# A change to a kernel

A Trainium2 kernel in raw Bass. Each change is traced through the code before it is run; then its result is given, and at the end why.

## The inputs

From the reference program:

~~~python
D_MODEL = 1024
BATCH = 1
SEQ = 1024
DEPTH = 1
GRID_W = 64
CTX_LEN = 256
N_HEADS = 8
N_KV_HEADS = 2
HEAD_DIM = 64
GROUP = N_HEADS // N_KV_HEADS
ATTN_W = N_HEADS * HEAD_DIM
KV_W = N_KV_HEADS * HEAD_DIM
WINDOW = 128
BLOCK = 128
HYENA_W = D_MODEL // 2
HYENA_ORDER = 2
FILTER_BANDS = 16
FILTER_EMB = 1 + 2 * FILTER_BANDS
FILTER_HIDDEN = 64
DECAY_TARGET = 1e-2
FAST_DECAY_PCT = 0.3
SLOW_DECAY_PCT = 1.5
ROPE_BASE = 10000.0
AXIS_ROT = HEAD_DIM // 2
N_EXPERTS = 16
EC_CAPACITY = 2
D_FF = 2048
N_BRANCHES = 2
EPS = 1e-6
NEG = -1e30
OFF_Q = 3 * HYENA_W
OFF_K = OFF_Q + ATTN_W
OFF_V = OFF_K + KV_W
OFF_G = OFF_V + KV_W
IN_W = OFF_G + N_BRANCHES * D_MODEL
kernel_name = 'hybrid_hyena_swa_ec_dit_layer'
~~~

The reference program's inputs, by name, type and shape:

~~~text
x: float32 [1, 1024, 1024]
c: float32 [1, 1024]
ctx: float32 [1, 256, 1024]
c_ctx: float32 [1024]
ada_w: float32 [1, 1024, 6144]
ada_b: float32 [1, 6144]
norm1: float32 [1, 1024]
norm2: float32 [1, 1024]
w_in: float32 [1, 1024, 4352]
conv_w: float32 [1, 3, 1536]
conv_b: float32 [1, 1536]
filt_w1: float32 [1, 33, 64]
filt_b1: float32 [1, 64]
filt_w2: float32 [1, 64, 64]
filt_b2: float32 [1, 64]
filt_w3: float32 [1, 64, 64]
filt_b3: float32 [1, 64]
filt_freq: float32 [1, 64]
filt_out: float32 [1, 64, 2048]
hyena_bias: float32 [1, 2, 512]
q_norm: float32 [1, 64]
k_norm: float32 [1, 64]
attn_sink: float32 [1, 8]
w_branch_a: float32 [1, 512, 1024]
w_branch_b: float32 [1, 512, 1024]
w_out: float32 [1, 1024, 1024]
router: float32 [1, 1024, 16]
w_gate: float32 [1, 16, 1024, 2048]
w_up: float32 [1, 16, 1024, 2048]
w_down: float32 [1, 16, 2048, 1024]
~~~

## The kernel

This version passes the check below. Parts that the changes do not touch are left out, as marked.

~~~python
from contextlib import ExitStack
import numpy as np
import concourse.bass as bass
from concourse import mybir
P = 128
D = 1024
L = 1024
LC = 256
KD = D // P
NT = L // P
NTC = LC // P
NTA = NT + NTC
# ... lines 13 to 15 left out
HC = HY // 2
# ... lines 17 to 21 left out
HD = 64
# ... lines 23 to 25 left out
NE = 16
# ... lines 27 to 40 left out
NG = NH + NKV
# ... lines 42 to 50 left out
AX = mybir.AxisListType.X
# ... lines 52 to 60 left out
RAW, PARTS = 12, 4
# ... lines 62 to 70 left out
def shape_constants():
# ... lines 72 to 76 left out
    lo, hi = np.log(1e-2) / 1.5, np.log(1e-2) / 0.3
# ... lines 78 to 102 left out
def build(nc, A, out):
    root = ExitStack()
    with root:
        taken = []
        def sem(name):
            taken.append(nc.alloc_semaphore(name=name))
            return taken[-1]
# ... lines 110 to 114 left out
            def sb(name, shape, dt=F32):
                return stack.enter_context(nc.sbuf_tensor(name, shape, dt))
# ... lines 117 to 120 left out
        sb, _ = scope(root)
# ... lines 122 to 126 left out
        g["ident"] = sb("ident", [P, P])
# ... lines 128 to 130 left out
        g["A2"] = sb("A2", [P, KD])
        g["mod"] = sb("mod", [P, 48, 2])
        g["g1row"] = sb("g1row", [P, D])
# ... lines 134 to 136 left out
        with ExitStack() as s12:
# ... lines 138 to 147 left out
            g["tf"] = right.enter_context(nc.sbuf_tensor("dft_in", [P, 10, FC, LQ], F32, side="right"))
# ... lines 149 to 154 left out
        with ExitStack() as s:
# ... lines 156 to 169 left out
            g["ring"] = root.enter_context(nc.sbuf_tensor("ring", [P, RAW, 2048], F32, side="right"))
# ... lines 171 to 181 left out
def front(g):
    nc, sem, A = g["nc"], g["sem"], g["A"]
    ident, ones, cols1, cols2, mod = g["ident"], g["ones"], g["cols1"], g["cols2"], g["mod"]
# ... lines 185 to 202 left out
    with ExitStack() as s:
        sb, ps = g["scope"](s)
        sig = sb("sig", [P, 2 * KD])
        ss, rt, r0, tt = (sb(n, [P, NTA]) for n in ("ss", "rt", "r0", "tt"))
        scale = sb("mod_scale", [P, KD, 2])
        ssq, root, rstd, tmp = (sb(n, [P, NTA, NG]) for n in ("ssq", "q_root", "rstd", "q_tmp"))
        w = sb("w_raw", [P, 2, KD, UW])
        w_hi, w_lo = [sb("w_hi0", [P, KD, UW], F32R)], [sb("w_lo0", [P, KD, UW], F32R)]
        with ExitStack() as below:
# ... lines 212 to 221 left out
            xn = sbb("xn", [P, NG, HD])
# ... lines 223 to 225 left out
        junk = sb("junk", [P, D])[:]
# ... lines 227 to 255 left out
        ss_ready, root_ready, norm_step, xn_ready = sem("ss_ready"), sem("root_ready"), sem("norm_step"), sem("xn_ready")
# ... lines 257 to 264 left out
        small_in, sq_ready, ssq_ready = sem("small_in"), sem("sq_ready"), sem("ssq_ready")
# ... lines 266 to 271 left out
        GATES = QKV_UNITS + HY_UNITS
        ROWS_AT = UNITS - 2
        def ada_parts(u):
            parts = (u,) if u < GATES else (2 * u - GATES, 2 * u - GATES + 1)
            return [m for m in parts if m < ADA]
        with nc.Block() as block:
# ... lines 278 to 350 left out
            def _(act):
# ... lines 352 to 393 left out
                def square(t):
                    act.wait_ge(x_in[t // 2], 16)
                    if t:
                        act.wait_ge(ss_ready, t)
                    act.activation(junk, x[:, t, :], ACT.Square, accum_out=ss[:, t:t + 1]).then_inc(ss_ready, 1)
# ... lines 399 to 403 left out
                act.activation(rt[:, 0:NT], ss[:, 0:NT], ACT.Sqrt).then_inc(root_ready, 1)
                high_part(0)
                act.wait_ge(mod_ready, 4)
                for i, (h, k) in enumerate(GROUPS):
# ... lines 408 to 418 left out
                    act.activation(h_hi[:, k, a:a + n], hf[:, i % 3, :n], ACT.Copy).then_inc(hi_ready, 1)
# ... lines 420 to 424 left out
                    if i == 10:
                        act.wait_ge(norm_step, 7)
                        act.activation(rt[:, NT:], ss[:, NT:], ACT.Sqrt).then_inc(root_ready, 1)
# ... lines 428 to 434 left out
                for i in range(EARLY, len(groups)):
# ... lines 436 to 442 left out
                    if u == QKV_UNITS + 1 and i == first[u]:
                        act.wait_ge(q_step, 1)
                        act.activation(root[:], ssq[:], ACT.Sqrt).then_inc(q_root, 1)
                    evacuate(i)
            @block.vector
            def _(dve):
# ... lines 449 to 481 left out
                def norm_tokens(a, b):
                    for t in range(a, b):
                        dve.tensor_scalar(x[:, t, :], x[:, t, :], r0[:, t:t + 1], None, ALU.mult).then_inc(xn_ready, 1)
# ... lines 485 to 489 left out
                def mean_squares(a, b):
                    dve.wait_ge(ss_ready, b)
                    dve.tensor_scalar(ss[:, a:b], ss[:, a:b], 1.0 / D, EPS, ALU.mult, ALU.add).then_inc(norm_step, 1)
# ... lines 493 to 498 left out
                for v in range(2):
                    dve.tensor_tensor(mod[:, 0:16, v], p_mod[:, v:32:2], cols1[:, 0:16], ALU.add).then_inc(mod_ready, 1)
# ... lines 501 to 546 left out
                def head_squares(i):
# ... lines 548 to 552 left out
                    dve.tensor_tensor(sq[:, 0:w_], src, src, ALU.mult).then_inc(sq_ready, 1)
                    dve.wait_ge(sq_ready, i + 1)
# ... lines 555 to 557 left out
                def norm_heads(i):
# ... lines 559 to 568 left out
                    dve.tensor_tensor(xn[:, NH:], x[:, NH:], r_[:, NH:], ALU.mult).then_inc(rope_step, 1)
                    rope_steps += 1
                    dve.wait_ge(rope_step, rope_steps)
                    if i >= NT:
                        dve.tensor_tensor(x[:, NH:], xn[:, NH:], wrow[:, NH:], ALU.mult).then_inc(qn_ready, 1)
                        return
                    dve.tensor_tensor(xn[:], xn[:], wrow[:], ALU.mult).then_inc(rope_step, 1)
# ... lines 576 to 587 left out
                def gate_rows():
                    dve.wait_ge(sums_done, ADA)
                    dve.tensor_tensor(mod[:, 16:48, 0], p_mod[:, 0:32], cols1[:, 16:48], ALU.add).then_inc(mod2_ready, 1)
                    dve.wait_ge(mod2_ready, 1)
                    dve.scalar_tensor_tensor(out=g["A2"][:], in0=mod[:, 32:40, 0], scalar=1.0, in1=cols1[:, 56:64],
                                             op0=ALU.add, op1=ALU.mult).then_inc(mod2_ready, 1)
# ... lines 594 to 654 left out
            def _(pe):
# ... lines 656 to 661 left out
                def project(i):
# ... lines 663 to 669 left out
                    hi, lo = w_hi[u % 2], w_lo[u % 2]
# ... lines 671 to 702 left out
                pe.transpose(p_rows[:, 80:136], rows2[:], ident[0:56, 0:56]).then_inc(rows_t, 1)
# ... lines 704 to 729 left out
                for i, (h, k) in enumerate(GROUPS):
# ... lines 731 to 733 left out
                    pe.wait_ge(xn_ready, tiles[-1] + 1)
# ... lines 735 to 746 left out
def inverse_root(dve, act_root, step, at, v, root, r, tmp, roots=1):
    dve.wait_ge(act_root, roots)
    dve.reciprocal(r, root).then_inc(step, 1)
    dve.wait_ge(step, at + 1)
    dve.tensor_tensor(tmp, r, r, ALU.mult).then_inc(step, 1)
    dve.wait_ge(step, at + 2)
    dve.tensor_tensor(tmp, tmp, v, ALU.mult).then_inc(step, 1)
    dve.wait_ge(step, at + 3)
    dve.tensor_scalar(tmp, tmp, -0.5, 1.5, ALU.mult, ALU.add).then_inc(step, 1)
    dve.wait_ge(step, at + 4)
    dve.tensor_tensor(r, r, tmp, ALU.mult).then_inc(step, 1)
    dve.wait_ge(step, at + 5)
def attention(g):
    nc, sem, A = g["nc"], g["sem"], g["A"]
    ident, qkv = g["ident"], g["qkv"]
    U = NT * NH
    SC = HD ** -0.5
    with ExitStack() as s:
        sb, ps = g["scope"](s)
# ... lines 766 to 772 left out
        mx, nm, rs = (sb(n, [P, U]) for n in ("mx", "nm", "rs"))
# ... lines 774 to 787 left out
        s_done, max_ready, shift_ready, exp_ready = sem("s_done"), sem("max_ready"), sem("shift_ready"), sem("exp_ready")
# ... lines 789 to 809 left out
        with nc.Block() as block:
# ... lines 811 to 847 left out
            def _(act):
# ... lines 849 to 856 left out
                def k_high(job, src):
                    a, b = KEYS[job]
                    act.wait_ge(qk_turned, job)
# ... lines 860 to 862 left out
                def k_beside(job):
                    a, b = KEYS[job]
                    act.wait_ge(qk_hi, job)
# ... lines 866 to 882 left out
                def output_copy(n):
# ... lines 884 to 886 left out
                    act.activation(o_raw[:], values_bank(n)[:], ACT.Copy).then_inc(o_copied, 1)
                for u in range(U):
                    n, h = divmod(u, NH)
                    a = first_column(n)
                    act.wait_ge(shift_ready, u + 1)
# ... lines 892 to 894 left out
                    act.activation(probs[:, u % 3, 0:768 - a], p_s[:, u % 2, a:768], ACT.Exp, bias=nm[:, u:u + 1],
                                   scale=SC, accum_out=rs[:, u:u + 1]).then_inc(exp_ready, 1)
# ... lines 897 to 911 left out
            def _(dve):
# ... lines 913 to 919 left out
                def k_low(job, src):
                    a, b = KEYS[job]
                    dve.wait_ge(qk_hi, job)
# ... lines 923 to 926 left out
                def shift(u):
# ... lines 928 to 930 left out
                    dve.reduce_max(mx[:, u:u + 1], p_s[:, u % 2, first_column(n):768], AX).then_inc(max_ready, 1)
                    dve.wait_ge(max_ready, u + 1)
                    dve.tensor_scalar(nm[:, u:u + 1], mx[:, u:u + 1], -SC, sinks[:, j, kv:kv + 1], ALU.mult, ALU.min)\
                       .then_inc(shift_ready, 1)
# ... lines 935 to 943 left out
                def sink_difference(n):
                    if n >= 2:
                        dve.wait_ge(es_ready, n - 1)
                    dve.wait_ge(shift_ready, NH * (n + 1))
                    dve.tensor_tensor(es0[:, n % 2], nm[:, NH * n:NH * n + NH], sinks[:].rearrange("p j k -> p (j k)"),
                                      ALU.subtract).then_inc(es0_ready, 1)
                def denominators(n):
# ... lines 951 to 954 left out
                    dve.tensor_tensor(r[:, n % 2], rs[:, NH * n:NH * n + NH], es[:, n % 2], ALU.add).then_inc(r_step, 1)
                    dve.wait_ge(r_step, 2 * n + 1)
                    dve.reciprocal(r[:, n % 2], r[:, n % 2]).then_inc(r_step, 1)
# ... lines 958 to 1001 left out
            def _(pe):
# ... lines 1003 to 1069 left out
                def turn_r(n):
# ... lines 1071 to 1074 left out
                    pe.transpose(p_q[0:NH, 0:P], r[:, n % 2], ident[:]).then_inc(r_turned, 1)
# ... lines 1076 to 1120 left out
        mm = pe.matmul(out, table[:, h, P * c:P * c + P], x[:, h], start=first and h == 0, stop=last and h == FC - 1)
    return mm
def spectra(g, KS, ti):
    nc, sem, A = g["nc"], g["sem"], g["A"]
    hid, fpm, decay, tf, ya = g["hid"], g["fpm"], g["decay"], g["tf"], g["ya"]
    SETS = 2 * ORD
    with ExitStack() as s:
        sb, ps = g["scope"](s)
# ... lines 1129 to 1131 left out
        half = sb("k_half", [P, 2, 2, 2, HC])
        pj = ps("p_k", [P, 4, 2, 512])
        bias_in = [sem(f"bias_in{i}") for i in range(2)]
        v_in = sem("v_in")
        job, freed = sem("k_job"), sem("k_freed")
# ... lines 1137 to 1145 left out
        with nc.Block() as block:
# ... lines 1147 to 1162 left out
            def _(pe):
                def filters(i):
                    o, ch = i // 2, HC * (i % 2)
                    for q in range(2):
# ... lines 1167 to 1169 left out
                        for h in range(FC):
                            at = 2 * P * q + P * h
                            for half_ in range(2):
# ... lines 1173 to 1175 left out
                                if h == FC - 1:
                                    mm.then_inc(job, 1)
                def spectrum(i):
                    pe.wait_ge(pm_ready, 4 * (i + 1))
                    p, m = ([pm_at(i)[:, FC * q:FC * q + FC, z] for q in range(4)] for z in range(2))
                    for c in range(FC):
# ... lines 1182 to 1187 left out
                        class_sum(pe, b[:, 1, 1], tf[:, 1], m[0], c).then_inc(job, 1)
# ... lines 1189 to 1198 left out
                        class_sum(pe, b[:, 1, 1], tf[:, 8], m[3], c, first=False).then_inc(job, 1)
# ... lines 1200 to 1206 left out
            def _(act):
                for i in range(SETS):
                    for c in range(FC):
                        k, n = FC * i + c, spectrum_job(i, c, 0)
                        act.wait_ge(job, n + 1)
# ... lines 1212 to 1216 left out
            def _(dve):
                def filters(i):
                    ch = HC * (i % 2)
                    if i >= 2:
                        dve.wait_ge(job, spectrum_job(i - 2, FC - 1, 1) + 1)
                    for q in Q:
                        n = filter_job(i, q)
                        out = pm_at(i)[:, FC * q:FC * q + FC]
                        dve.wait_ge(job, n + 1)
                        ins = dve.tensor_tensor(out, pj[:, n % 4].rearrange("p h (z n) -> p h z n", z=2),
                                                decay[:, FC * q:FC * q + FC, ch:ch + HC].unsqueeze(2)
                                                .broadcast_to([P, FC, 2, HC]), ALU.mult).then_inc(freed, 1)
# ... lines 1229 to 1242 left out
                def spectrum(i):
                    for c in range(FC):
# ... lines 1245 to 1250 left out
                        dve.tensor_tensor(half[:, k % 2, 0], cp[:, k % 2], other, ALU.add).then_inc(half_ready, 1)
                        dve.tensor_tensor(half[:, k % 2, 1], cp[:, k % 2], other, ALU.subtract).then_inc(freed, 1)
# ... lines 1253 to 1255 left out
                        dve.wait_ge(job, n + 1)
                        odd = pj[:, n % 4].rearrange("p a (z n) -> p a z n", z=2)
                        k4 = KS[:, i, c].rearrange("p z (a b) n -> p b a z n", b=2)
                        dve.tensor_tensor(k4[:, 0], half[:, k % 2], odd, ALU.add).then_inc(ks_ready, 1)
                        dve.tensor_tensor(k4[:, 1], half[:, k % 2], odd, ALU.subtract).then_inc(freed, 1)
# ... lines 1261 to 1268 left out
def convolve(g, KS, ti):
    nc, sem, A = g["nc"], g["sem"], g["A"]
    ident, ya, tf = g["ident"], g["ya"], g["tf"]
    SETS = 2 * ORD
    N = SETS * FC
    with ExitStack() as s:
        sb, ps = g["scope"](s)
# ... lines 1276 to 1284 left out
        pj = ps("p_j", [P, 2, 512])
# ... lines 1286 to 1292 left out
        step, spec_ready = sem("wave_step"), sem("spec_ready")
# ... lines 1294 to 1297 left out
        def first_bank(kind, i):
            return 4 * through_banks.index((kind, i))
        with nc.Block() as block:
# ... lines 1301 to 1332 left out
            def _(pe):
                def turn(i):
                    if i >= 2:
                        pe.wait_ge(gated, 2 * (i - 1))
                    for par in range(2):
                        for q2 in range(2):
# ... lines 1339 to 1341 left out
                            for h in range(FC):
                                for j in range(2):
                                    at = 4 * P * h + 2 * q2 + par
                                    to = HC * h + P * j
                                    mm = pe.transpose(pj[:, n % 2, to:to + P],
                                                      ya[:, 2 * (i % 2) + j, at:at + 4 * P - 3:4], ident[:])
                            mm.then_inc(filled, 1)
                def forward(k):
                    i, c = divmod(k, FC)
                    for odd in range(2):
                        for bank in range(2):
# ... lines 1353 to 1357 left out
                            for z in range(2):
                                q = 2 * bank + 1 if odd else 2 * (bank ^ z)
                                mm = class_sum(pe, pj[:, n % 2, HC * z:HC * z + HC], tf[:, 2 * q + z],
# ... lines 1361 to 1413 left out
            def _(act):
                def turned(i):
                    for par in range(2):
                        for q2 in range(2):
                            n = first_bank("turn", i) + 2 * par + q2
                            act.wait_ge(filled, n + 1)
                            act.activation(ut[:, i % 2, par, q2].rearrange("p h n -> p (h n)"), pj[:, n % 2], ACT.Copy)\
                               .then_inc(emptied, 1)
                def transformed(k):
                    for odd in range(2):
                        for bank in range(2):
# ... lines 1425 to 1428 left out
                            act.activation(cp[:, odd, bank], pj[:, n % 2], ACT.Copy).then_inc(emptied, 1)
                def branch(j):
# ... lines 1431 to 1433 left out
                    act.activation(staged[:], p_b[:, j % 2], ACT.Copy).then_inc(branch_read, 1)
                    act.wait_ge(branch_read, j + 1)
                    act.dma_start(g["mb_dram"][P * j:P * j + P, :], staged[:]).then_inc(branch_stored, 16)
                turned(0)
                transformed(0)
                transformed(1)
                turned(1)
# ... lines 1441 to 1446 left out
                turned(2)
# ... lines 1448 to 1450 left out
                turned(3)
# ... lines 1452 to 1458 left out
            def _(dve):
                half = wa[:].rearrange("p o (a z) n -> p o a z n", z=2)
                uv = wb[:].rearrange("p u (g z) n -> p u g z n", z=2)
                steps = 0
                def spectral(k):
# ... lines 1464 to 1466 left out
                    for odd in range(2):
                        dve.wait_ge(emptied, first_bank("forward", k) + 2 * odd + 2)
                        one, other = (cp[:, odd, bank].rearrange("p (z n) -> p z n", z=2) for bank in range(2))
                        dve.tensor_tensor(half[:, odd, 0], one, other, ALU.add).then_inc(step, 1)
                        if odd:
                            dve.tensor_tensor(half[:, 1, 1, 1], one[:, 0], other[:, 0], ALU.subtract).then_inc(step, 1)
                            dve.tensor_tensor(half[:, 1, 1, 0], one[:, 1], other[:, 1], ALU.subtract).then_inc(x_read, 1)
                        else:
                            dve.tensor_tensor(half[:, 0, 1], one, other, ALU.subtract).then_inc(x_read, 1)
                    steps += 3
                    dve.wait_ge(step, steps)
# ... lines 1478 to 1481 left out
                    dve.tensor_tensor(x4[:, 0], half[:, 0], half[:, 1], ALU.add).then_inc(step, 1)
                    dve.tensor_tensor(x4[:, 1], half[:, 0], half[:, 1], ALU.subtract).then_inc(step, 1)
                    steps += 2
                    dve.wait_ge(step, steps)
                    dve.tensor_tensor(wa[:], wb[:], KS[:, i, c], ALU.mult).then_inc(step, 1)
                    dve.wait_ge(step, steps + 1)
                    dve.tensor_tensor(wb[:, 0], wb[:, 0], KI, ALU.mult).then_inc(step, 1)
                    dve.tensor_tensor(wa[:, 0], wa[:, 0], wa[:, 1], ALU.subtract).then_inc(step, 1)
                    dve.tensor_tensor(wb[:, 1], wb[:, 1], KR, ALU.mult).then_inc(step, 1)
                    dve.wait_ge(step, steps + 4)
                    dve.tensor_tensor(wa[:, 1], wb[:, 0], wb[:, 1], ALU.add).then_inc(step, 1)
                    steps += 5
                    dve.wait_ge(step, steps)
                    y = wa[:].rearrange("p z (g h) n -> p h g z n", h=2)
                    dve.tensor_tensor(uv[:, 0], y[:, 0], y[:, 1], ALU.add).then_inc(step, 1)
                    dve.tensor_tensor(uv[:, 1, 0], y[:, 0, 0], y[:, 1, 0], ALU.subtract).then_inc(step, 1)
                    dve.tensor_tensor(uv[:, 1, 1, 1], y[:, 0, 1, 0], y[:, 1, 1, 0], ALU.subtract).then_inc(step, 1)
                    dve.tensor_tensor(uv[:, 1, 1, 0], y[:, 0, 1, 1], y[:, 1, 1, 1], ALU.subtract).then_inc(step, 1)
                    steps += 4
                    dve.wait_ge(step, steps)
# ... lines 1502 to 1519 left out
def merge(g):
    nc, sem, A = g["nc"], g["sem"], g["A"]
    ident, mod, A2, ring = g["ident"], g["mod"], g["A2"], g["ring"]
    ya, yb, wa, wb = g["ya"], g["yb"], g["wa"], g["wb"]
    mT_hi, mT_lo, wo_hi, wo_lo = g["mT_hi"], g["mT_lo"], g["wo_hi"], g["wo_lo"]
    wo = ring[:, 0:4].rearrange("p s n -> p (s n)").rearrange("p (k n) -> p k n", n=D)
    XB = 2
    with ExitStack() as s:
        sb, ps = g["scope"](s)
        sb("merge_inputs", [P, 3, NCH, D])
        x_new = sb("x_new", [P, XB, D])
        step = sb("m_step", [P, D])
        mb = step[:].rearrange("p (b n) -> p b n", b=2)
        xn = sb("x_normed", [P, 2, D])
        gates = xn[:].rearrange("p b (v n) -> p b v n", v=2)
        h2 = sb("h2", [P, 2, KD, P])
# ... lines 1536 to 1542 stand in the diff
        pj = ps("p_m", [P, 4, 2, 512])
        o_in, r_in = sem("wo_in"), sem("router_in")
        gates_in = [sem(f"gates_in{i}") for i in range(2)]
        mb_in = [sem(f"mb_in{i}") for i in range(2)]
        xr_in = [sem(f"xr_in{i}") for i in range(XB)]
        job, read = sem("m_job"), sem("m_read")
        mul, mt_ready, mt_hi, mt_lo = sem("m_mul"), sem("mt_ready"), sem("mt_hi"), sem("mt_lo")
        wo_high, wo_low = sem("wo_hi_ready"), sem("wo_lo_ready")
# ... lines 1551 to 1556 stand in the diff
        x_stored = [sem(f"x_stored{i}") for i in range(XB)]
        xn_stored = [sem(f"xn_stored{i}") for i in range(2)]
        M = 2 * KD
        NO = KD
        jobs = [("m", i) for i in range(M)]
        for t in range(NT - 1):
            jobs.append(("o", t))
            if t >= 2:
# ... lines 1565 to 1575 stand in the diff
                for i in range(M):
                    if i >= 2:
                        sp.wait_ge(mt_ready, i - 1)
                    h, j = divmod(i, KD)
                    sp.dma_start(gates[:, i % 2], g["gate_dram"][:, half(h)]
                                 .rearrange("(v c p) t -> c p v t", v=2, p=P)[j]).then_inc(gates_in[i % 2], 16)
                    if h == 0:
                        sp.dma_start(mb[:, i % 2], g["mb_dram"][P * j:P * j + P, :]).then_inc(mb_in[i % 2], 16)
                    if i == 1:
                        sp.dma_start(wo, A["w_out"][0].rearrange("(c p) n -> p c n", p=P)).then_inc(o_in, 16)
                        sp.dma_start(router[:], A["router"][0].rearrange("(c p) n -> p c n", p=P)).then_inc(r_in, 16)
                for t in range(NT):
# ... lines 1588 to 1604 stand in the diff
                for i in range(XB):
                    sp.wait_ge(x_stored[i], 16 * len(range(i, NT, XB)))
            @block.tensor
            def _(pe):
                def project(t, n):
                    if t % 4 == 0 and n == 0:
                        pe.wait_ge(mt_lo, KD * (t // 4 + 1))
# ... lines 1612 to 1618 stand in the diff
                                   wo_hi[:, k, half(n)], wo_lo[:, k, half(n)], k == 0, k == KD - 1)
                    return mm
                pe.wait_ge(g["merge_in"], 48)
                for kind, t in jobs:
                    if kind == "m":
                        h, j = divmod(t, KD)
                        if t >= 4:
                            pe.wait_ge(read, t - 3)
                        for br, (w, y) in enumerate(((wa, ya), (wb, yb))[:h + 1]):
                            for c in range(NCH):
                                mm = pe.matmul(pj[:, t % 4, br], w[:, c, P * j:P * j + P], y[:, c, half(h)],
                                               start=c == 0, stop=c == NCH - 1)
                    elif kind == "o":
                        if t == 0:
                            project(0, 0)
                            project(1, 0)
                        elif 2 <= t < NT - 1:
                            project(t, 0)
# ... lines 1637 to 1660 stand in the diff
            @block.scalar
            def _(act):
                def out_high(k, n):
                    act.activation(wo_hi[:, k, half(n)], wo[:, k, half(n)], ACT.Copy).then_inc(wo_high, 1)
                for i in range(M):
                    h, j = divmod(i, KD)
                    if i >= KD:
                        act.wait_ge(o_in, 16)
                        act.wait_ge(job, KD)
                        out_high(i - KD, 0)
                    act.wait_ge(mt_ready, i + 1)
                    act.activation(mT_hi[:, j, half(h)], ta[:, i % 2], ACT.Copy).then_inc(mt_hi, 1)
# ... lines 1673 to 1689 stand in the diff
            def _(pool):
                pool.memset(aff[:], 0.0).then_inc(aff_zero, 1)
            @block.vector
            def _(dve):
                def out_low(k, n):
                    dve.wait_ge(wo_high, NO * n + k + 1)
                    dve.tensor_tensor(wo_lo[:, k, half(n)], wo[:, k, half(n)], wo_hi[:, k, half(n)].bitcast(F32),
                                      ALU.subtract).then_inc(wo_low, 1)
                def gated(i):
                    b = pj[:, i % 4]
                    dve.wait_ge(job, i + 1)
                    dve.wait_ge(gates_in[i % 2], 16 * (i // 2 + 1))
                    if i >= 2:
                        dve.wait_ge(mt_lo, i - 1)
# ... lines 1704 to 1709 left out
                    dve.tensor_tensor(tb[:, i % 2], gates[:, i % 2, 1], second, ALU.mult).then_inc(read, 1)
                    dve.wait_ge(mul, i + 1)
                    dve.wait_ge(read, i + 1)
                    dve.tensor_tensor(ta[:, i % 2], ta[:, i % 2], tb[:, i % 2], ALU.add).then_inc(mt_ready, 1)
                def merged_low(i):
                    h, j = divmod(i, KD)
                    dve.wait_ge(mt_hi, i + 1)
                    dve.tensor_tensor(mT_lo[:, j, half(h)], ta[:, i % 2], mT_hi[:, j, half(h)].bitcast(F32), ALU.subtract)\
                       .then_inc(mt_lo, 1)
                for i in range(M):
                    if i >= KD + 4:
                        for k in range(2):
                            dve.wait_ge(job, KD + 4)
                            out_low(2 * (i - KD - 4) + k, 0)
                    gated(i)
# ... lines 1725 to 1780 stand in the diff
    if i < GU:
        c, q = divmod(i, 2 * HU)
        w = g["A"]["w_gate"] if q < HU else g["A"]["w_up"]
        rows, columns = slice(256 * (q % HU), 256 * (q % HU) + 256), slice(D * c, D * c + D)
    else:
        j = i - GU
        w, rows, columns = g["A"]["w_down"], slice(256 * j, 256 * j + 256), slice(0, D)
    src = w[0][bass.ds(e, 1), rows, columns].rearrange("e (k p) n -> p (e k) n", p=P)
    sp.dma_start(g["ring"][:, i % RAW].rearrange("p (k n) -> p k n", k=2), src).then_inc(g["raw_in"][i % RAW], 16)
def experts(g):
    nc, sem, A = g["nc"], g["sem"], g["A"]
    aff = g["affT"]
    ident, A2, mod, g2row = g["ident"], g["A2"], g["mod"], g["g2row"]
    idx, gate, ring, raw_in = g["idx"], g["gate"], g["ring"], g["raw_in"]
    with ExitStack() as s:
        sb, ps = g["scope"](s)
# ... lines 1797 to 1800 left out
        with ExitStack() as below:
# ... lines 1802 to 1806 left out
            later, apart = sbb("later", [P, NE]), sbb("apart", [P, NE])
        a_hi, a_lo = sb("a_hi", [P, FF // P, P], F32R), sb("a_lo", [P, FF // P, P], F32R)
        xe, yo = g["g1row"], g["late"]
# ... lines 1810 to 1818 left out
        as_float, turned, kept = sem("as_float"), sem("turned"), sem("kept")
# ... lines 1820 to 1826 left out
        def each_expert(eng, body, first=True, last=True):
            body(0, True, False)
            with eng.Fori(1, NE - 1) as e:
                body(e, False, False)
            body(NE - 1, False, True)
        with nc.Block() as block:
# ... lines 1833 to 1842 left out
            def _(pool):
# ... lines 1844 to 1858 left out
                halves = g["out"][0].rearrange("t (h n) -> (t h) n", h=2)
                def body(e, first, last):
# ... lines 1861 to 1868 left out
                    add(halves, yo[:, 0:512], 0)
                    pool.wait_ge(yo_ready, e + 2)
                    add(halves, yo[:, 512:D], 1)
                gather(0)
                each_expert(pool, body)
                pool.wait_ge(added, 16 * NE + 16)
            @block.scalar
            def _(act):
                def high_part(e, i, before=None):
# ... lines 1878 to 1880 left out
                    act.activation(r_hi[:, i % PARTS], ring[:, i % RAW], ACT.Copy).then_inc(hi_ready, 1)
                def turn_x(e, q, n, bank):
                    act.wait_ge(turn, n + 1)
                    for k in range(4):
                        ins = act.activation(xf[:, q, k, :], p_t[:, bank, P * k:P * k + P], ACT.Identity,
                                             bias=mod[:, 24 + 4 * q + k, 0:1], scale=A2[:, 4 * q + k:4 * q + k + 1])
                    ins.then_inc(turn_f, 1)
                    act.wait_ge(turn_f, 2 * e + q + 1)
                    act.activation(x_hi[:, 4 * q:4 * q + 4, :], xf[:, q], ACT.Copy).then_inc(turn_hi, 1)
                def body(e, first, last):
                    for i in range(EU):
# ... lines 1892 to 1899 left out
                        if i in TURN_AT:
# ... lines 1901 to 1906 left out
                            act.activation(a_hi[:, 4 * q:4 * q + 4, :].rearrange("p k m -> p (k m)"), p_t[:, q % 2],
                                           ACT.Copy).then_inc(turn_hi, 1)
# ... lines 1909 to 1914 left out
            def _(dve):
# ... lines 1916 to 1927 left out
                def body(e, first, last):
                    for i in range(EU):
# ... lines 1930 to 1958 left out
                        if i == EU - 1:
                            dve.wait_ge(gate_ready, e + 1)
                            for h in range(2) if last else (slice(0, D),):
                                half = slice(512 * h, 512 * h + 512) if last else h
                                dve.wait_ge(unit_done, EU * e + EU - 1 + h if last else EU * e + EU)
                                dve.scalar_tensor_tensor(out=yo[:, half], in0=p_y[:, half], scalar=gate_e[:, 0:1],
                                                         in1=g2row[:, half], op0=ALU.mult, op1=ALU.mult)\
                                   .then_inc(yo_ready, 1)
                for r in range(CAP // 8):
                    at = slice(8 * r, 8 * r + 8)
# ... lines 1969 to 1977 left out
                dve.wait_ge(turned, 1)
                dve.tensor_copy(lists[:], p_c[:, 0].rearrange("p (v n) -> p v n", v=2)[:, :, 0:AFF]).then_inc(lists_ready, 1)
                dve.wait_ge(mirrored, 1)
                first = [lists[:, v, 0:NE] for v in range(2)]
                second = [p_c[:, 1, NE * v:NE * v + NE] for v in range(2)]
# ... lines 1983 to 1999 left out
            def _(pe):
                def turn_x(e, q, n, bank):
# ... lines 2002 to 2005 left out
                    for k in range(4):
                        mm = pe.transpose(p_t[:, bank, P * k:P * k + P], xe[:, P * (4 * q + k):P * (4 * q + k) + P],
                                          ident[:])
                    mm.then_inc(turn, 1)
                def turn_a(e, q, n):
                    pe.wait_ge(au_ready, FH2 * e + q // 2 + 1)
                    pe.wait_ge(turn_lo, n - 1)
                    for k in range(4):
                        mm = pe.transpose(p_t[:, q % 2, P * k:P * k + P], au[:, q % 2, P * k:P * k + P], ident[:])
                    mm.then_inc(turn, 1)
                def body(e, first, last):
                    for i in range(EU):
                        pe.wait_ge(lo_ready, EU * e + i + 1)
                        hi, lo = r_hi[:, i % PARTS], r_lo[:, i % PARTS]
                        if i < GU:
# ... lines 2021 to 2028 left out
                            for k in range(2):
                                kk = 2 * (q % HU) + k
                                for h in range(2):
                                    at = slice(D * k + 512 * h, D * k + 512 * h + 512)
# ... lines 2033 to 2066 left out
                pe.transpose(p_c[:, 0, 256:256 + AFF], idx_f[:], ident[0:AFF, 0:AFF]).then_inc(turned, 1)
# ... lines 2068 to 2093 left out
~~~

## The check

Each version is built for the chip and then run in the instruction-level simulator with its race detector on. The run must end, and the outputs must be finite and agree with the reference within bounds. A version can fail by a data race, a semaphore race, a deadlock, NaN or inf, wrong values, a read of memory that it has not written, or a refusal by the build. The simulator fills memory that was never written with NaN and refuses most reads of bytes that still belong to an earlier tile.

## Change 1, to the kernel above

~~~diff
--- before.py
+++ after.py
@@ -1536,7 +1536,9 @@
         ta, tb = (h2[:, i].rearrange("p k n -> p (k n)").rearrange("p (b n) -> p b n", b=2) for i in range(2))
         junk = g["late"]
         ss, rt, rs, tmp = (sb(n, [P, NT]) for n in ("ss2", "rt2", "rs2", "tmp2"))
+        parts = sb("ss2_parts", [P, 2, NT])
         router = sb("router_w", [P, KD, NE])
+        scaled, shift = sb("router_scaled", [P, KD, NE]), sb("router_shift", [P, NE])
         lg, ex = sb("lg", [P, NT, NE]), sb("ex", [P, NT, NE])
         aff = sb("aff", [P, NT // 2, AFF])
         mxl, sm = sb("mxl", [P, NT]), sb("sml", [P, NT])
@@ -1551,6 +1553,7 @@
         xnew_ready, sq_ready = sem("xnew_ready"), sem("sq2_ready")
         v_step, rt_ready, xn_ready = sem("v2_step"), sem("rt2_ready"), sem("xn2_ready")
         h_ready = sem("h2_ready")
+        scaled_ready, shift_ready, lg_ready = sem("router_scaled"), sem("router_shift"), sem("lg_ready")
         sm_step, exp_done = sem("sm_step"), sem("ex_ready")
         aff_zero = sem("aff_zero")
         aff_t = sem("aff_t")
@@ -1565,11 +1568,14 @@
                 jobs.append(("l", t - 2))
             if t >= 1:
                 jobs.append(("h", t - 1))
-        jobs += [("p", NT - 1), ("h", NT - 2), ("o", NT - 1), ("l", NT - 3), ("l", NT - 2), ("h", NT - 1), ("l", NT - 1)]
+        jobs += [("p", NT - 1), ("h", NT - 2), ("l", NT - 3), ("o", NT - 1), ("h", NT - 1), ("l", NT - 2), ("i", NT - 1),
+                 ("l", NT - 1)]
         n_job = {j: i + 1 for i, j in enumerate(jobs)}
         def half(n):
             return slice(512 * n, 512 * n + 512)
-        logit_bank = pj[:, 3, 0, 0:NT * NE].rearrange("p (t e) -> p t e", e=NE)
+        shift_bank = pj[:, 3, 1, NT * NE:NT * NE + NE]
+        def logit_bank(t):
+            return pj[:, 3, t % 2, NE * t:NE * t + NE]
         with nc.Block() as block:
             @block.sync
             def _(sp):
@@ -1588,17 +1594,18 @@
                     if t >= XB:
                         sp.wait_ge(x_stored[t % XB], 16 * (t // XB))
                         sp.wait_ge(xn_ready, t - XB + 1)
+                        sp.wait_ge(job, n_job[("h", t - XB)])
                     sp.dma_start(x_new[:, t % XB], A["x"][0, P * t:P * t + P, :]).then_inc(xr_in[t % XB], 16)
                     if t == 1:
                         sp.wait_ge(wo_low, 2 * NO)
                         for i in range(4):
                             load_unit(sp, g, 0, i)
                     if t >= 1:
-                        sp.wait_ge(xnew_ready, t)
+                        sp.wait_ge(xnew_ready, 2 * t)
                         sp.dma_start(g["out"][0, P * (t - 1):P * t, :], x_new[:, (t - 1) % XB, :])\
                           .then_inc(x_stored[(t - 1) % XB], 16)
                 sp.wait_ge(job, n_job[("o", NT - 1)])
-                sp.wait_ge(xnew_ready, NT)
+                sp.wait_ge(xnew_ready, 2 * NT)
                 sp.dma_start(g["out"][0, L - P:L, :], x_new[:, (NT - 1) % XB, :]).then_inc(x_stored[(NT - 1) % XB], 16)
                 for i in range(4, RAW):
                     load_unit(sp, g, 0, i)
@@ -1612,7 +1619,7 @@
                     if t == 0:
                         pe.wait_ge(wo_low, NO * (n + 1))
                     if n == 0:
-                        pe.wait_ge(read, M + t - 1 if t >= 2 else M - 2 + t)
+                        pe.wait_ge(read, M + 2 * (t - 1) if t >= 2 else M - 2 + t)
                     for k in range(KD):
                         at = slice(P * t, P * t + P)
                         mm = three(pe, pj[:, t % 2, n], mT_hi[:, k, at], mT_lo[:, k, at],
@@ -1637,24 +1644,33 @@
                         mm = project(t, 1)
                     elif kind == "p":
                         mm = project(t, 0)
-                    elif kind == "h":
-                        pe.wait_ge(xn_ready, t + 1)
+                    elif kind in "hi":
+                        halves = range(2) if t < NT - 1 else range(1) if kind == "h" else range(1, 2)
                         if t:
-                            pe.wait_ge(h_ready, KD * t)
+                            pe.wait_ge(h_ready, 2 * t)
                         else:
                             pe.wait_ge(read, M)
-                        for k in range(KD):
-                            mm = pe.transpose(pj[:, 2, k // 4, P * (k % 4):P * (k % 4) + P], xn[:, t % 2, P * k:P * k + P],
-                                              ident[:])
+                        for n in halves:
+                            pe.wait_ge(xnew_ready, 2 * t + n + 1)
+                            for k in range(4):
+                                mm = pe.transpose(pj[:, 2, n, P * k:P * k + P],
+                                                  x_new[:, t % XB, 512 * n + P * k:512 * n + P * k + P], ident[:])
                     else:
                         if t == 0:
                             pe.wait_ge(r_in, 16)
+                            for k in range(KD):
+                                pe.matmul(shift_bank, mod[:, 24 + k, 0:1].broadcast_to([P, P]), router[:, k, :],
+                                          start=k == 0, stop=k == KD - 1)
+                            pe.wait_ge(scaled_ready, 1)
+                        else:
+                            pe.wait_ge(lg_ready, max(t - 1, 1))
                         for k in range(KD):
-                            pe.wait_ge(h_ready, KD * t + k + 1)
-                            mm = pe.matmul(pj[:, 3, 0, NE * t:NE * t + NE], h2[:, t % 2, k, :], router[:, k, :],
+                            if k % 4 == 0:
+                                pe.wait_ge(h_ready, 2 * t + k // 4 + 1)
+                            mm = pe.matmul(logit_bank(t), h2[:, t % 2, k, :], scaled[:, k, :],
                                            start=k == 0, stop=k == KD - 1)
                     mm.then_inc(job, 1)
-                pe.wait_ge(sm_step, 7)
+                pe.wait_ge(sm_step, 6)
                 for t in range(NT // 2):
                     mm = pe.transpose(pj[0:AFF, 2, 0, P * t:P * t + P], aff[:, t, :], ident[:])
                 mm.then_inc(aff_t, 1)
@@ -1673,17 +1689,43 @@
                 act.wait_ge(job, M)
                 for k in range(NO):
                     out_high(k, 1)
-                for t in range(NT):
-                    act.wait_ge(xnew_ready, t + 1)
-                    if t:
-                        act.wait_ge(sq_ready, t)
-                    act.activation(junk[:], x_new[:, t % XB, :], ACT.Square, accum_out=ss[:, t:t + 1]).then_inc(sq_ready, 1)
-                    act.wait_ge(v_step, 6 * t + 1)
+                def square(t, n):
+                    act.wait_ge(xnew_ready, 2 * t + n + 1)
+                    if t or n:
+                        act.wait_ge(sq_ready, 2 * t + n)
+                    act.activation(junk[:, half(n)], x_new[:, t % XB, half(n)], ACT.Square,
+                                   accum_out=parts[:, n, t:t + 1]).then_inc(sq_ready, 1)
+                def root(t):
+                    act.wait_ge(v_step, 7 * t + 2)
                     act.activation(rt[:, t:t + 1], ss[:, t:t + 1], ACT.Sqrt).then_inc(rt_ready, 1)
+                def turned(t, n):
+                    act.wait_ge(job, n_job[("i" if (t, n) == (NT - 1, 1) else "h", t)])
+                    if t == 0:
+                        act.wait_ge(mt_lo, M)
+                    if t >= 2:
+                        act.wait_ge(job, n_job[("l", t - 2)])
+                    act.activation(h2[:, t % 2, 4 * n:4 * n + 4, :].rearrange("p k m -> p (k m)"), pj[:, 2, n], ACT.Copy)\
+                       .then_inc(h_ready, 1)
+                def store(t):
                     act.wait_ge(xn_ready, t + 1)
                     act.dma_start(g["xn2_dram"][P * t:P * t + P, :], xn[:, t % 2, :]).then_inc(xn_stored[t % 2], 16)
-                act.wait_ge(sm_step, 3)
+                for t in range(NT - 1):
+                    square(t, 0)
+                    square(t, 1)
+                    root(t)
+                    for n in range(2 if t else 0):
+                        turned(t - 1, n)
+                    store(t)
+                for n in range(2):
+                    turned(NT - 2, n)
+                square(NT - 1, 0)
+                turned(NT - 1, 0)
+                square(NT - 1, 1)
+                root(NT - 1)
+                turned(NT - 1, 1)
+                act.wait_ge(sm_step, 2)
                 act.activation(ex[:], lg[:], ACT.Exp).then_inc(exp_done, 1)
+                store(NT - 1)
                 for i in range(2):
                     act.wait_ge(xn_stored[i], 16 * (NT // 2))
             @block.gpsimd
@@ -1725,56 +1767,68 @@
                     merged_low(i)
                 for k in range(NO):
                     out_low(k, 1)
-                def new_rows(t):
-                    xt, c = x_new[:, t % XB, :], slice(t, t + 1)
-                    dve.wait_ge(job, n_job[("o", t)])
+                dve.wait_ge(r_in, 16)
+                dve.tensor_tensor(scaled[:], router[:], A2[:].unsqueeze(2).broadcast_to([P, KD, NE]), ALU.mult)\
+                   .then_inc(scaled_ready, 1)
+                def new_rows(t, n):
+                    xt = x_new[:, t % XB, half(n)]
+                    dve.wait_ge(job, n_job[("p" if (t, n) == (NT - 1, 0) else "o", t)])
                     if t:
-                        dve.wait_ge(xnew_ready, t)
-                    dve.tensor_tensor(step[:], pj[:, t % 2].rearrange("p a n -> p (a n)"), g["g1row"][:], ALU.mult)\
-                       .then_inc(read, 1)
-                    dve.wait_ge(read, M + t + 1)
+                        dve.wait_ge(xnew_ready, 2 * t + n - 1)
+                    dve.tensor_tensor(step[:, half(n)], pj[:, t % 2, n], g["g1row"][:, half(n)], ALU.mult).then_inc(read, 1)
+                    dve.wait_ge(read, M + 2 * t + n + 1)
                     dve.wait_ge(xr_in[t % XB], 16 * (t // XB + 1))
-                    dve.tensor_tensor(xt, xt, step[:], ALU.add).then_inc(xnew_ready, 1)
-                    dve.wait_ge(sq_ready, t + 1)
+                    dve.tensor_tensor(xt, xt, step[:, half(n)], ALU.add).then_inc(xnew_ready, 1)
+                def row_root(t):
+                    c = slice(t, t + 1)
+                    dve.wait_ge(sq_ready, 2 * t + 2)
+                    dve.tensor_tensor(ss[:, c], parts[:, 0, c], parts[:, 1, c], ALU.add).then_inc(v_step, 1)
+                    dve.wait_ge(v_step, 7 * t + 1)
                     dve.tensor_scalar(ss[:, c], ss[:, c], 1.0 / D, EPS, ALU.mult, ALU.add).then_inc(v_step, 1)
-                    inverse_root(dve, rt_ready, v_step, 6 * t + 1, ss[:, c], rt[:, c], rs[:, c], tmp[:, c], t + 1)
-                    dve.wait_ge(xnew_ready, t + 1)
+                    inverse_root(dve, rt_ready, v_step, 7 * t + 2, ss[:, c], rt[:, c], rs[:, c], tmp[:, c], t + 1)
+                def normed_rows(t):
+                    dve.wait_ge(xnew_ready, 2 * t + 2)
                     if t >= 2:
                         dve.wait_ge(xn_stored[t % 2], 16 * (t // 2))
-                        dve.wait_ge(job, n_job[("h", t - 2)])
-                    dve.tensor_scalar(xn[:, t % 2, :], xt, rs[:, c], None, ALU.mult).then_inc(xn_ready, 1)
-                def modulated(t):
-                    dve.wait_ge(job, n_job[("h", t)])
+                    dve.tensor_scalar(xn[:, t % 2, :], x_new[:, t % XB, :], rs[:, t:t + 1], None, ALU.mult)\
+                       .then_inc(xn_ready, 1)
+                def logits(t):
+                    dve.wait_ge(job, n_job[("l", t)])
+                    if t == 0:
+                        dve.tensor_copy(shift[:], shift_bank).then_inc(shift_ready, 1)
+                        dve.wait_ge(shift_ready, 1)
+                    dve.scalar_tensor_tensor(out=lg[:, t], in0=logit_bank(t), scalar=rs[:, t:t + 1], in1=shift[:],
+                                             op0=ALU.mult, op1=ALU.add).then_inc(lg_ready, 1)
+                for t in range(NT - 1):
+                    for n in range(2):
+                        new_rows(t, n)
+                    row_root(t)
+                    normed_rows(t)
                     if t >= 2:
-                        dve.wait_ge(job, n_job[("l", t - 2)])
-                    for k in range(KD):
-                        dve.tensor_scalar(h2[:, t % 2, k, :], pj[:, 2, k // 4, P * (k % 4):P * (k % 4) + P],
-                                          A2[:, k:k + 1], mod[:, 24 + k, 0:1], ALU.mult, ALU.add).then_inc(h_ready, 1)
-                for t in range(NT - 1):
-                    new_rows(t)
-                    if t:
-                        modulated(t - 1)
-                modulated(NT - 2)
-                new_rows(NT - 1)
-                modulated(NT - 1)
-                dve.wait_ge(job, n_job[("l", NT - 1)])
-                dve.tensor_reduce(mxl[:], logit_bank, AX, ALU.max).then_inc(sm_step, 1)
+                        logits(t - 2)
+                new_rows(NT - 1, 0)
+                logits(NT - 3)
+                new_rows(NT - 1, 1)
+                logits(NT - 2)
+                row_root(NT - 1)
+                logits(NT - 1)
+                dve.wait_ge(lg_ready, NT)
+                dve.tensor_reduce(mxl[:], lg[:], AX, ALU.max).then_inc(sm_step, 1)
                 dve.wait_ge(sm_step, 1)
-                dve.tensor_copy(lg[:], logit_bank).then_inc(sm_step, 1)
-                dve.wait_ge(sm_step, 2)
                 dve.tensor_tensor(lg[:], lg[:], mxl[:].unsqueeze(2).broadcast_to([P, NT, NE]), ALU.subtract)\
                    .then_inc(sm_step, 1)
                 dve.wait_ge(exp_done, 1)
                 dve.tensor_reduce(sm[:], ex[:], AX, ALU.add).then_inc(sm_step, 1)
+                dve.wait_ge(sm_step, 3)
+                dve.reciprocal(sm[:], sm[:]).then_inc(sm_step, 1)
                 dve.wait_ge(sm_step, 4)
-                dve.reciprocal(sm[:], sm[:]).then_inc(sm_step, 1)
-                dve.wait_ge(sm_step, 5)
                 dve.wait_ge(aff_zero, 1)
                 for h in range(2):
                     tiles = slice(h * NT // 2, (h + 1) * NT // 2)
                     dve.tensor_tensor(aff[:, :, 32 * h:32 * h + NE], ex[:, tiles],
                                       sm[:, tiles].unsqueeze(2).broadcast_to([P, NT // 2, NE]), ALU.mult)\
                        .then_inc(sm_step, 1)
+                normed_rows(NT - 1)
                 dve.wait_ge(aff_t, 1)
                 dve.tensor_copy(g["affT"], pj[0:AFF, 2, 0])
 def load_unit(sp, g, e, i):
~~~

### Trace

1. Hunks in order.
 - SBUF: new `parts` [P,2,8], `scaled` [P,8,16], `shift` [P,16].
 - Semaphores: `scaled_ready`, `shift_ready`, `lg_ready`.
 - Job tail becomes p7, h6, l5, o7, h7, l6, i7, l7. Logits sit in `pj[:,3,t%2]`, the shift in `pj[:,3,1,128:144]`.
 - Sync: the reload of `x_new` gains a wait on job h(t-2); `xnew_ready` now counts two per tile.
 - PE: `project` waits on doubled `read` counts; h/i transposes read `x_new`; the l job adds shift matmuls and uses `scaled`; the last wait is `sm_step` 6.
 - ACT: half squares, `root`, `turned` (PSUM slot 2 to h2), `store`.
 - DVE: half-row updates, `row_root`, `normed_rows`, `logits`, and a shorter softmax.

2. Space. The additions are 64 + 512 + 64 = 640 bytes per partition. The total cannot be formed from the printed lines, and growth is small. Three semaphores are added; the other count is left out.

3. Algebra. The old logit was sum over d of (x·rs·A2 + mod[24+k])·router. The new one is rs·sum(x·(router·A2)) + sum(mod[24+k]·router). The shift matmul's stationary operand is `mod[:, 24 + k, 0:1].broadcast_to([P, P])`, so all 128 output rows hold the same sum over partitions and k. `shift_bank` is [P,16], matching `router[:, k, :]`. The operand steps one row in dim 0 and repeats along the free dim; the Trainium skill puts only the partition rule on dim 0 and lets later dims be element steps. `h2`, `x_new` and `scaled` come from `sb` calls with no dtype, as `router` does. The formula agrees.

4. Does every new name have a writer? `scaled` is written by DVE after `r_in` 16, and PE waits `scaled_ready` 1. `shift` is copied after job l0 with its own wait. `parts` comes from both `accum_out` columns, and `row_root` waits `sq_ready` 2t+2. `lg` is written eight times before `wait_ge(lg_ready, NT)`. `mod` and `A2` are finished in an earlier block. Closed.

5. Counts. `read` reaches M+2t+n+1 after (t,n), as its wait says. project(2,0) waits M+2: both halves of tile 0 read. project(7,0) waits M+12: tiles 0 to 5, so slot 1 of tile 5 is free. project(0,0) waits 14 (slot 0's last m job, 12, is read at 13); project(1,0) waits 15 (job 13 read at 14). `v_step` per tile is sum, scale, then five in `inverse_root`: 7. `root` waits 7t+2, and `inverse_root` starts at 7t+2 and ends at 7t+7. They agree.

6. In `new_rows`, is `step[:, half(n)]` overwritten too soon? The wait is `xnew_ready` 2t+n-1; the add of (t-1,n) is increment 2(t-1)+n+1, the same number. For t=0, `step` aliases `mb`, whose users in `gated` precede `dve.wait_ge(mul, i + 1)` and `read`; lines 1704 to 1709 are left out, and that region is unchanged.

7. `x_new` reuse. The load of tile 2 waits `x_stored[0]` 16, `xn_ready` 1 and job h0. Readers of tile 0 are ACT squares (covered through `sq_ready` into `row_root` and then `xn_ready`), the normalising op, the output DMA and the PE transposes. All four are covered. Tile 7 waits h5, which transposes both halves since 5 < 7. The split tile 7 has no later load.

8. Slot 2 banks. h(0) waits `read` M, so m14 has left. h(t) waits `h_ready` 2t, so both ACT copies of tile t-1 are done. h7 writes (2,0) and i7 writes (2,1); ACT may read (2,0) during i7. The Trainium skill calls two engines on one bank and quadrant a collision; these are different banks. The final aff transposes into (2,0) follow l7's `h_ready` waits 15 and 16. Closed by those waits.

9. Slot 3 banks. m15's read is covered by h0's `read` M, which precedes l0. l0 writes the shift in (3,1), then logits in (3,0). l1 writes (3,1): could DVE still be copying the shift? `max(t - 1, 1)` makes it wait `lg_ready` 1, after the shift copy. l2 also waits 1: logits(0) read. l6 waits 5, l7 waits 6: logits 4 and 5. DVE reading logits(t-1) meets PE writing the other bank. A `start` matmul clears bits in its bank, not data, and each group is finished before the next opens, so accumulation stands.

10. h2 reuse. turned(0) waits `mt_lo` M, past all ta/tb use (ta is h2[:,0], tb is h2[:,1]). turned(t) for t≥2 waits job l(t-2). l(t) waits `h_ready` 2t+1 at k=0 and 2t+2 at k=4. For tile 7, copies come as 15 (after h7) and 16 (after i7). Good.

11. Deadlock, first trips. PE: o0, o1, h0, o2, l0, h1, o3, l1, h2. ACT t=0: squares, root, store(0). Of PE's jobs, DVE t=0 needs only o0. ACT t=1 does root(1) before turned(0), so DVE's `row_root(1)` never waits behind h0. Load 2 needs h0 and the stored tile 0, issued by sync at t=1. DVE t=2 updates, then normalises after store(0), then logits(0) waits l0, which needs turned(0). l1 needs `lg_ready` 1, given at DVE t=2. No cycle.

12. Middle trip, t=5. PE batch o5, l3, h4: o5 needs `read` M+8 (tile 3); l3 needs `lg_ready` 2 (logits(1), DVE t=3) and `h_ready` 8 (turned(3), ACT t=4); h4 needs `xnew_ready` 10. ACT t=5 does root(5), then turned(4) waiting on h4 and l2, then store(5). DVE's normed_rows(5) waits store(3). It all flows.

13. Tail. p7 needs `read` M+12; h6 needs `h_ready` 12 and `xnew_ready` 14. ACT turned(6) waits h6 and l4. DVE: new_rows(7,0) after p7, logits(5) after l5, new_rows(7,1) after o7, logits(6) after l6, then row_root(7). h7 needs `h_ready` 14 and `xnew_ready` 15, both without o7's rows. turned(7,0) waits h7 and l5. l6 needs `lg_ready` 5. i7 needs `xnew_ready` 16, given before DVE waits for l6. ACT square(7,1) and root(7) then meet `v_step` 51, since `row_root` comes after l6, which needs nothing later from ACT. turned(7,1) follows, then l7, then logits(7). No cycle.

14. Softmax and last store. `sm_step`: max 1, subtract 2 (ACT waits 2), sum 3, reciprocal 4, two products 5 and 6; PE waits 6. normed_rows(7) waits `xn_stored[1]` 48: stores 1, 3, 5. ACT issues store(7) after Exp, and neither waits on the other in a ring. The final wait of 64 on each store semaphore matches four stores each.

15. Operand rules. `scalar_tensor_tensor` takes one PSUM tensor and one SBUF tensor, as does `tensor_tensor` in `new_rows`; the Trainium skill forbids only a second PSUM tensor. The ACT copy reads exactly one 512-column bank. Pool's only printed instruction in this block is a memset of `aff` in SBUF. The semaphores `router_scaled` and `router_shift` share names with tensors; whether the builder keeps one name space is not shown, a small residual risk.

16. Weighing. No fault was found. The riskiest access is l1's write into the bank holding the shift, closed by `pe.wait_ge(lg_ready, max(t - 1, 1))`. Next is the split last tile, closed by the `i` job and the `h_ready` counts 15 and 16. Remaining risk lies in the unseen space total and the builder's view of the zero-step stationary operand. The forecast is a pass.

Verdict before the run: it passes the check (chance of passing: 87 in 100).

### Result

The version passed the check. It also gave the right result on a Trainium2 chip.

## Why change 1 passed

A near version failed with a data race:

~~~text
PsumBankConflict: PSUM bank conflict (core 0): PE WRITE(p_m) and the earlier DVE READ(p_m) both use PSUM bank 6, partitions 0-31, and nothing orders them: the earlier instruction is DVE instruction #970 and engine PE is only synchronized with DVE instructions through #962.
[cut]
~~~

From that version to this one:

~~~diff
--- before.py
+++ after.py
@@ -1574,6 +1574,7 @@
         def half(n):
             return slice(512 * n, 512 * n + 512)
-        logit_bank = pj[:, 3, 0, 0:NT * NE].rearrange("p (t e) -> p t e", e=NE)
-        shift_bank = pj[:, 3, 1, 0:NE]
+        shift_bank = pj[:, 3, 1, NT * NE:NT * NE + NE]
+        def logit_bank(t):
+            return pj[:, 3, t % 2, NE * t:NE * t + NE]
         with nc.Block() as block:
             @block.sync
@@ -1662,8 +1663,10 @@
                                           start=k == 0, stop=k == KD - 1)
                             pe.wait_ge(scaled_ready, 1)
+                        else:
+                            pe.wait_ge(lg_ready, max(t - 1, 1))
                         for k in range(KD):
                             if k % 4 == 0:
                                 pe.wait_ge(h_ready, 2 * t + k // 4 + 1)
-                            mm = pe.matmul(pj[:, 3, 0, NE * t:NE * t + NE], h2[:, t % 2, k, :], scaled[:, k, :],
+                            mm = pe.matmul(logit_bank(t), h2[:, t % 2, k, :], scaled[:, k, :],
                                            start=k == 0, stop=k == KD - 1)
                     mm.then_inc(job, 1)
@@ -1795,5 +1798,5 @@
                         dve.tensor_copy(shift[:], shift_bank).then_inc(shift_ready, 1)
                         dve.wait_ge(shift_ready, 1)
-                    dve.scalar_tensor_tensor(out=lg[:, t], in0=logit_bank[:, t], scalar=rs[:, t:t + 1], in1=shift[:],
+                    dve.scalar_tensor_tensor(out=lg[:, t], in0=logit_bank(t), scalar=rs[:, t:t + 1], in1=shift[:],
                                              op0=ALU.mult, op1=ALU.add).then_inc(lg_ready, 1)
                 for t in range(NT - 1):
~~~

The weak place is PE writing logits while DVE reads earlier ones. Previously DVE read the logits only after `n_job[("l", NT - 1)]`; now `logits(t)` reads each tile while later l jobs run.

In the near version every tile's logits lay in `pj[:, 3, 0, ...]`. Counting [P, 4, 2, 512] in banks, that is bank 6, the bank in the message. No wait held an l job behind the previous `logits`, so PE was synchronised only through #962 while DVE #970 read. The message does not name the pair; it is likely an l matmul against the `scalar_tensor_tensor`, since the shift copy read bank 7. Disjoint columns do not help: the message's rule is the bank, and the Trainium skill says the same per bank and quadrant.

Here `pj[:, 3, t % 2, ...]` puts l(t) and `logits(t-1)` in different banks, and `pe.wait_ge(lg_ready, max(t - 1, 1))` means `logits(t-2)`, last in the same bank, has been read. For t = 1 the value 1 also covers the shift copy from bank 7. l7 waits 6, so tiles 0 to 5 are read.

The version passed the simulator and gave the right result on a chip.

The trace in hindsight. Step 9 decided it: it names the bank of each l job, and `max(t - 1, 1)` as the wait covering `logits(t-2)` and the shift copy. The recounts agree: 640 bytes, `read` M+12 for project(7,0), `v_step` 51 for root(7), `sm_step` 6, and 48 and 64 on the store semaphores.

Step 2 rested on a space total that cannot be formed, and step 15 left open the shared names `router_scaled` and `router_shift`. Step 16 left open the zero-step stationary operand. The pass settles all three for this build.

To carry over. When reads of a PSUM bank move from after a whole run of matmuls to between them, check that each later matmul either targets another bank or quadrant or is ordered after the last read of its own bank and quadrant; disjoint columns do not separate two engines.
